# A change to a kernel

A Trainium2 kernel in raw Bass. Each change is traced through the code before it is run; then its result is given, and at the end why.

## The inputs

From the reference program:

~~~python
D_MODEL = 1024
BATCH = 1
SEQ = 512
DEPTH = 2
N_A = DEPTH // 2
N_B = DEPTH - N_A
DIFF_HEADS = 8
DIFF_HEAD_DIM = 64
DIFF_V_DIM = 2 * DIFF_HEAD_DIM
DIFF_QK_WIDTH = DIFF_HEADS * 2 * DIFF_HEAD_DIM
DIFF_V_WIDTH = DIFF_HEADS * DIFF_V_DIM
MLA_HEADS = 8
MLA_NOPE = 128
MLA_ROPE = 64
MLA_V = 128
Q_LORA = 384
KV_LORA = 256
D_FF = 4 * D_MODEL
ROPE_THETA = 10000.0
EPS = 1e-6
SUBLN_EPS = 1e-5
Q_BLOCK = 128
DEPTH_2 = 1
HEAD_DIM = 64
MIX_WIDTH = D_MODEL
GROUP_WIDTH = MIX_WIDTH // 4
CONV_WIDTH = 3
POOL_WINDOWS = (2, 4, 8, 16)
POOL_GROUP = GROUP_WIDTH // len(POOL_WINDOWS)
DSA_HEADS = GROUP_WIDTH // HEAD_DIM
IDX_HEADS = 8
IDX_DIM = 64
DSA_TOPK_MAX = 256
MOBA_HEADS = GROUP_WIDTH // HEAD_DIM
MOBA_BLOCK = 256
MOBA_TOPB_MAX = 3
REL_BUCKETS = 32
REL_MAX_DIST = 128
N_ATTN_HEADS = DSA_HEADS + MOBA_HEADS
D_FF_2 = -(-8 * D_MODEL // (3 * 256)) * 256
PLE_DIM = 256
MOBA_Q_BLOCK = 64
RMS_EPS = 1e-6
IN_COLS = sum(SPLIT_SIZES)
_drawn_inputs = setup_inputs
def setup_inputs(seed=0):
    out = dict(first_inputs(seed))
    for name, value in second_inputs(seed + 1).items():
        if name != "x":
            out[name + "_2"] = value
    return out
def setup_inputs(seed=0):
    import zlib
    import numpy as np
    out = dict(_drawn_inputs(seed))
    spreads = {}
    factors = {'lambda_q2': 8.0,
     'kv_in_norm_g': 7.063,
     'kv_norm_g': 7.062,
     'q_norm_g': 8.0,
     'pool_scale_2': 2.68,
     'g_ple_2': 23.573}
    for name, (base, spread) in spreads.items():
        noise = np.random.default_rng([zlib.crc32(name.encode()), seed]).standard_normal(out[name].shape)
        drawn = base * np.exp(spread * noise) if base else spread * noise
        out[name] = __import__('jax').numpy.asarray(drawn.astype(out[name].dtype))
    for name, factor in factors.items():
        out[name] = (out[name] * factor).astype(out[name].dtype)
    return out
~~~

## The kernel

This version passes the check below. Parts that the changes do not touch are left out, as marked.

~~~python
from contextlib import ExitStack
import numpy as np
import concourse.bass as bass
from concourse import mybir
F32 = mybir.dt.float32
F32R = mybir.dt.float32r
BF16 = mybir.dt.bfloat16
ALU = mybir.AluOpType
ACT = mybir.ActivationFunctionType
AX = mybir.AxisListType
P = 128
S = 512
QT = S // P
# ... lines 14 to 16 left out
HEADS = 8
# ... lines 18 to 27 left out
    at = 0
# ... lines 29 to 53 left out
SSQ = [sum(ADDED[:n]) for n in range(N_NORMS + 1)]
STATS = [n if n < 7 else n - 1 for n in range(N_NORMS)]
QKV_STEPS = range(5, 12)
# ... lines 57 to 62 stand in the diff
    return c is not None and c % 3 != 2
def score_banks(n):
    return 0 if n <= SWAP else 2
# ... lines 66 to 79 left out
QUARTERS = [slice(KD // 4 * 256 * j, KD // 4 * 256 * (j + 1)) for j in range(4)]
FIRST, SECOND = slice(0, KD // 2 * 256), slice(KD // 2 * 256, KD * 256)
# ... lines 82 to 84 left out
POOL_GROUPS = ((0, slice(0, 64), 0, 2), (0, slice(64, 128), 1, 4), (1, slice(0, 64), 2, 8), (1, slice(64, 128), 3, 16))
# ... lines 86 to 89 left out
    pair, par = jb // 2, jb % 2
# ... lines 91 to 109 left out
ROWLEN = P * QT * (QT + 1) // 2
# ... lines 111 to 113 left out
def build(nc, wst, xT, gains, cos, sin, ident_in, mask_in, lam, pT_in, tab_in, buckets_in, pool_w_in, pool_fix_in, outT):
    ctx = ExitStack()
    with ctx:
        def sem(name):
            return ctx.enter_context(nc.semaphore(name))
        base = [(nc.sbuf_base + 31) // 32 * 32]
        top = nc.sbuf_usable_end
        def at(name, shape, dt, offset):
            return nc.alloc_sbuf_tensor_at(name, shape, dt, offset=offset)
# ... lines 123 to 134 left out
        xb_at = base[0]
# ... lines 136 to 158 left out
        negmin = sb("negmin", [P, 2, 8])
        rowsum, rinv = sb("rowsum", [P, 2, 8]), sb("rinv", [P, 2, QT])
        coef2, eps_o = sb("coef2", [P, 2, QT]), sb("eps_o", [P, HEADS, QT])
# ... lines 162 to 172 stand in the diff
        mask_row = at("mask_row", [P, S], F32, G + 64 * K)
        whi.append(at("whi_late", [P, CHUNK], F32R, G + 16 * K))
        wlo.append(at("wlo_late", [P, CHUNK], F32R, G + 24 * K))
# ... lines 176 to 180 left out
        squares0 = at("squares0", [P, KD, S], F32, xb_at + 16 * K)
# ... lines 182 to 186 left out
        cq2, ck2 = (at(n, [P, 2, S], F32, G + (20 + 4 * j) * K) for j, n in enumerate(("cq2", "ck2")))
        cv = at("cv", [P, QT, 256], F32, G + 28 * K)
        dq2, dk2 = (at(n, [P, 2, S], F32, G + (32 + 4 * j) * K) for j, n in enumerate(("dq2", "dk2")))
# ... lines 190 to 243 left out
        ps = [ctx.enter_context(nc.psum_tensor(f"ps{b}", [P, S], F32)) for b in range(8)]
# ... lines 245 to 252 left out
        bank_free = [sem(f"bank_free{b}") for b in range(4)]
# ... lines 254 to 281 left out
        rope_done = sem("rope_done")
        lam_done = sem("lam_done")
        kr_zero = sem("kr_zero")
        lam_exp = sem("lam_exp")
        score_done = sem("score_done")
# ... lines 287 to 292 stand in the diff
        kr_full = sem("kr_full")
        mask_done = sem("mask_done")
        mask_row_done = sem("mask_row_done")
# ... lines 296 to 300 left out
        tr_done = sem("tr_done")
        ptc_done = sem("ptc_done")
        o_done = sem("o_done")
# ... lines 304 to 358 left out
        def _(sp):
# ... lines 360 to 363 left out
            def load_pairs(c0, c1):
                with sp.Fori(0, (c1 - c0) // 2) as i:
                    for s in range(2):
# ... lines 367 to 382 stand in the diff
                sp.dma_start(raw[0][:, QUARTERS[j]], wst[0][:, QUARTERS[j]])\
                    .then_inc(first_full[j] if j < 3 else raw_full[0], 16)
# ... lines 385 to 395 left out
            for dst, src in consts:
                sp.dma_start(dst, src).then_inc(const_loaded, 16)
            for c in range(2, 6):
                load(c, c % 2)
            stage_diff(0)
            stage_diff(1)
            for c in range(6, 9):
                load(c, c % 2)
# ... lines 404 to 411 stand in the diff
            sp.wait_ge(rope_lo, 1)
            for hf in range(2):
                for row in (0, 64):
                    sp.dma_start(mla_kr[row + 32 * hf:row + 32 * hf + 32, :].bitcast(F32), k_eo_hi[0:32, hf, :].bitcast(F32))\
                        .then_inc(kr_full, 16)
                sp.dma_start(mla_kr_lo[32 * hf:32 * hf + 32, :].bitcast(F32), k_eo_lo[0:32, hf, :].bitcast(F32)).then_inc(kr_full, 16)
            sp.wait_ge(rope_lo, 5)
            for n in range(HEADS):
                tile = T["uq"] + 4 + n
                sp.wait_ge(bank_free[tile % 4], tile // 4 + 1)
                par, rows = n % 2, slice(32 * (n % 4), 32 * (n % 4) + 32)
# ... lines 423 to 425 left out
                for hf in range(2):
                    sp.dma_start(mla_qr[par][32 * hf:32 * hf + 32, :].bitcast(F32),
                                 qr_hi[2 * (n // 4) + hf][rows, :].bitcast(F32)).then_inc(mla_full[par], 16)
                    sp.dma_start(mla_qr[par][64 + 32 * hf:96 + 32 * hf, :].bitcast(F32),
                                 qr_lo[rows, 2 * (n // 4) + hf, :].bitcast(F32)).then_inc(mla_full[par], 16)
                if n >= 2:
                    sp.wait_ge(o_done, HEADS + n - 1)
# ... lines 433 to 458 left out
        def _(pe):
# ... lines 460 to 570 left out
            def broadcast(n, src=None):
                if src is None:
                    pe.wait_ge(rstd_t_done, n + 1)
                    src = rstd_t[:, 4 * n:4 * n + 4]
# ... lines 575 to 597 left out
            def mlp(stage, norm, xhi, xlo, hhi, hlo, x0, hid0, rows=False):
                c, t = C[stage], T[stage]
                def one_round(r, first):
                    for u in range(4):
# ... lines 602 to 606 left out
                        features((c + u) % 2, c + u + 8 * r, t + 2 * u, xhi, xlo, per=16, i=r, hook=hook,
                                 fresh=(xh_done, xl_done, x0) if first and u == 0 else None)
# ... lines 609 to 622 left out
            tokens(c % 2, c + 2, T["qkv"] + 4, xa_hi, xa_lo)
            for u in (3, 4):
                features((c + u) % 2, c + u, T["qkv"] + 2 * u, xa_hi, xa_lo)
# ... lines 626 to 632 stand in the diff
                elif (n, i) == (SWAP + 1, 0):
                    for comp in range(2):
                        pe.wait_ge(bank_free[2 + comp], CHUNK_USE[8] + 1)
# ... lines 636 to 646 stand in the diff
                w_hi, w_lo = (w[c % 2][:, :].rearrange("p (k m) -> p k m", k=KD) for w in (whi, wlo))
                b = CHUNK_BANKS[c] + u
                if 0 in halves:
                    pe.wait_ge(bank_free[b], CHUNK_USE[c])
                    if c == SWAP + 6:
                        pe.wait_ge(score_free[u], 4 * (SWAP + 1))
                for half in halves:
                    if is_rope(c):
                        m = slice(u * P, u * P + P)
# ... lines 656 to 658 left out
                    else:
                        q = slice((2 * u + half) * P, (2 * u + half + 1) * P)
# ... lines 661 to 665 left out
            def transposes(src, ready, n, part=range(QT), turned=False, into=PT):
                for j in part:
# ... lines 668 to 677 left out
                    mm.then_inc(tr_done, 1)
            def weighted(src, vals, head, n, taken):
# ... lines 680 to 686 left out
                mm.then_inc(o_done, 1)
# ... lines 688 to 697 left out
            def diff_weighted(n):
                if n % 2 == 0:
                    c = 3 * (n // 2) + 2
                    for u in range(2):
                        pe.wait_ge(bank_free[CHUNK_BANKS[c] + u], CHUNK_USE[c] + 1)
                weighted(pT[n % 2], v_tok, n, n, oc_done)
            def diff_step(n):
                c = head_chunk(n)
                if n == SWAP:
                    diff_scores(n + 1, 0)
                qkv_part(c, 0, (0, 1))
                diff_transposes(n, (0, 1, 2))
                if n != SWAP:
                    diff_scores(n + 1, 0)
                diff_transposes(n, (3,))
                qkv_part(c, 1, (0,))
                diff_scores(n + 1, 1)
# ... lines 715 to 723 stand in the diff
                if ks[0] == 0 and 0 in tiles:
                    if u == 1:
                        pe.wait_ge(wo_half, 1)
# ... lines 727 to 734 left out
                for a in tiles:
                    for k in ks:
                        m = slice(a * P, a * P + P)
# ... lines 738 to 810 left out
            for q in range(QT):
                for half in range(2):
                    tt = t + 8 + 2 * q + half
                    bank_ready(tt)
                    for k in range(2):
                        rows, cols = slice(q * P, q * P + P), slice(512 * half, 512 * half + 512)
# ... lines 817 to 835 left out
            def mla_weighted(par, n):
# ... lines 837 to 843 left out
                mm.then_inc(o_done, 1)
# ... lines 845 to 894 left out
            def index_scores(i):
                for hd in range(IDX_HEADS):
# ... lines 897 to 902 left out
                    rows = slice(64 * (hd % 2), 64 * (hd % 2) + 64)
                    pe.matmul(ps[tt % 4][:, 0:P * (i + 1)], iq[rows, hd // 2, P * i:P * i + P],
                              (ik_iw, ik_odd)[hd % 2][rows, 0:P * (i + 1)], start=True, stop=True).then_inc(tile_done, 1)
            def scores2(pair, tiles):
                jobs = (2 * pair, 2 * pair + 1)
                for i in tiles:
# ... lines 909 to 913 left out
                    for jb in jobs:
                        q, k, _, hd = JOBS[jb]
                        rows = slice(64 * (hd % 2), 64 * (hd % 2) + 64)
# ... lines 917 to 928 left out
            def weighted2(pair):
# ... lines 930 to 941 left out
                mm.then_inc(o_done, 1)
# ... lines 943 to 1030 left out
        def _(act):
            def hi(c0, j, t_before):
# ... lines 1033 to 1036 left out
                act.activation(whi[slot][:, :], raw[slot][:, :], ACT.Copy).then_inc(whi_done, 1)
            def bank_out(t, per=0, i=0):
                act.wait_ge(bank_free[t % 4], t // 4 + 1 + (per // 4) * i)
            def x_hi(dst, src, scale):
                act.activation(dst, src, ACT.Copy, scale=scale).then_inc(xh_done, 1)
# ... lines 1042 to 1060 left out
            act.activation(whi[1][:, FIRST], raw[1][:, FIRST], ACT.Copy).then_inc(first_hi, 1)
            square0(ORDER0[1])
            act.wait_ge(raw_full[1], 16)
            act.activation(whi[1][:, SECOND], raw[1][:, SECOND], ACT.Copy).then_inc(whi_done, 1)
# ... lines 1065 to 1068 left out
            def take_v(c, u):
                b = CHUNK_BANKS[c] + u
                act.wait_ge(tile_done, 2 * c + u + 1)
                for half in range(2):
                    q = 2 * u + half
# ... lines 1074 to 1086 stand in the diff
                    j = 4 * comp + i
                    act.wait_ge(nm_done, 8 * n + 2 * i + comp + 1)
                    if i == 0 and comp == 0 and n >= 2:
                        act.wait_ge(tr_done, 4 * (n - 1))
                    act.activation(probs[par][:, comp, OFF[i]:OFF[i] + P * (i + 1)], ps[banks + comp][:, 0:P * (i + 1)],
                                   ACT.Exp, bias=negmin[:, par, j:j + 1], scale=-1.0,
                                   accum_out=rowsum[:, par, j:j + 1]).then_inc(score_free[comp], 1)
            def copy_pT(pT, par, n, part=range(QT), src=PT):
                for j in part:
                    i = TR_ORDER[j]
                    act.wait_ge(tr_done, 4 * n + TR_BANK[j])
                    if j == 0 and not (isinstance(n, int) and n < 2):
                        act.wait_ge(o_done, n - 1)
                    act.activation(pT[par][:, OFF[i]:OFF[i] + P * (i + 1)], src[i],
                                   ACT.Copy).then_inc(ptc_done, 1)
            def diff_copy_o(par, n):
                act.wait_ge(o_done, n + 1)
                if not (isinstance(n, int) and n < 2):
                    act.wait_ge(ot_done, n - 1)
                act.activation(o_raw[par][:, :, :].rearrange("p a b -> p (a b)"), O_PS[:, :],
                               ACT.Copy).then_inc(oc_done, 1)
# ... lines 1108 to 1110 left out
                act.activation(o_sq[:, :], o_raw[par][:, :, :].rearrange("p a b -> p (a b)"), ACT.Square).then_inc(sqo_done, 1)
            def head_hi(dst, n, n0, scale):
                act.wait_ge(ot_done, n0 + n + 1)
                act.activation(dst[:, n, :], OT[:, :], ACT.Copy, scale=scale).then_inc(xh_done, 1)
            def diff_step(n):
                c = head_chunk(n)
                if n >= 2:
                    head_hi(xb_hi, n - 2, 0, gsub[:, 0:1])
                if c is not None:
                    hi(c + 1, 0, 2 * c)
                elif n == HEADS - 2:
                    hi(C["wo_a"] + 1, 0, T["wo_a"])
                if n == HEADS - 2:
                    copy_pT(pT, n % 2, n, (0, 1, 2))
                    diff_exp(n + 1, 0)
                    copy_pT(pT, n % 2, n, (3,))
                elif n >= 0:
                    copy_pT(pT, n % 2, n)
                values = c is not None and not is_rope(c)
# ... lines 1130 to 1140 left out
                        take_v(c, 1)
                diff_exp(n + 1, 2)
                if n < 0:
# ... lines 1144 to 1149 stand in the diff
                diff_step(n)
            diff_square(0, HEADS - 2)
            c = C["wo_a"] + 2
            act.wait_ge(raw_full[c % 2], 16 * (c // 2 + 1))
            act.activation(whi[2][:, :], raw[c % 2][:, :], ACT.Copy).then_inc(whi_done, 1)
            copy_pT(pT, 1, HEADS - 1, src=PT_LAST)
# ... lines 1156 to 1159 left out
            def residual(stage, dst, gname, ahead=False):
                c, t = C[stage], T[stage]
                for u in range(4):
                    if u >= 3 * ahead:
                        hi(c + u + 1, 0, t + 2 * u)
                    if ahead and u == 1:
                        hi(c + 3, 0, t + 4)
# ... lines 1167 to 1169 left out
            def mlp(stage, hhi, dst, gname, rows=False):
                c, t = C[stage], T[stage]
                def one_round(r, first, last):
                    for u in range(4):
# ... lines 1174 to 1177 left out
                        if first and u == 2 and rows:
                            act.wait_ge(rows_mm, 1)
                            act.activation(bias_rows[0:HEADS, :], ps[PT0][0:HEADS, 0:ROWS], ACT.Copy).then_inc(rows_done, 1)
# ... lines 1181 to 1212 left out
            act.wait_ge(rope_done, 9)
            act.activation(k_eo_hi[0:32, :, :], k_eo[0:32, :, :], ACT.Copy).then_inc(rope_hi, 1)
# ... lines 1215 to 1229 left out
            for u in range(3):
                hi(c + u + 1, 0, t + 4 * u)
                if u < 2:
                    act.wait_ge(rope_done, 10 + u)
                    for j in (2 * u, 2 * u + 1):
                        act.activation(qr_hi[j][:, :], qr_eo[:, j, :], ACT.Copy).then_inc(rope_hi, 1)
            def mla_exp(par, n, tiles=range(QT)):
                for i in tiles:
                    b = (T["mla"] + i) % 4
                    act.wait_ge(nm_done, NM_DIFF + 4 * n + i + 1)
                    if i == 0 and not (isinstance(n, int) and n < 2):
                        act.wait_ge(tr_done, 4 * (HEADS + n - 1))
# ... lines 1242 to 1244 left out
            def mla_copy_pT(par, n):
                for j, i in enumerate(TR_ORDER):
                    act.wait_ge(tr_done, 4 * (HEADS + n) + TR_BANK[j])
                    if j == 0 and not (isinstance(n, int) and n < 2):
                        act.wait_ge(o_done, HEADS + n - 1)
                    act.activation(mla_pT[par][:, 0:i + 1, P * i:P * i + P],
                                   PT[i].rearrange("p (a b) -> p a b", a=i + 1),
                                   ACT.Copy).then_inc(ptc_done, 1)
            def mla_hi(par, n):
                act.wait_ge(o_done, HEADS + n + 1)
# ... lines 1255 to 1289 left out
            def exp2(pair, tiles):
                for i in tiles:
                    for jb in (2 * pair, 2 * pair + 1):
                        b, buf = T_JOB[jb][i] % 4, probs2[PROBS2[jb]]
                        act.wait_ge(nm_done, NM_MLA + 8 * pair + 2 * i + jb % 2 + 1)
                        if i == 0 and PROBS2_LAST[jb] is not None:
                            act.wait_ge(tr_done, 4 * (2 * HEADS + PROBS2_LAST[jb] + 1))
# ... lines 1297 to 1371 left out
            def half_high(c, half, t_before):
                act.wait_ge(raw_full[c % 2], 16 * (c // 2 + 1))
                act.wait_ge(tile_done, t_before)
                part, made = ((FIRST, half_hi), (SECOND, whi_done))[half]
                act.activation(whi[c % 2][:, part], raw[c % 2][:, part], ACT.Copy).then_inc(made, 1)
            def onto_residual(gname, n0, stage):
                def part(k):
                    done, order = (res_dve, RES_DVE) if k in RES_DVE else (res_pool, RES_POOL)
                    act.wait_ge(done, len(order) * n0 + order.index(k) + 1)
                    x_hi(xb_hi[:, k, :], h[:, k, :], g(gname, k))
# ... lines 1382 to 1402 left out
            def take_rstd(n):
                act.wait_ge(bc_done, n + 1)
                act.activation(rstd_f[:, :], BC[:, :], ACT.Copy).then_inc(rstd_f_done, 1)
            def gate_up(r, n):
                c, t = C[f"gu{r}"], T[f"gu{r}"]
                def pair(i, first=False):
                    for s in range(2):
# ... lines 1410 to 1422 left out
                        act.activation(xa_hi[:, 2 * i + s, :], hid_t[:, s, :], ACT.Copy).then_inc(hid_hi, 1)
# ... lines 1424 to 1463 left out
        def _(dve):
            def lo(c, slot):
                dve.wait_ge(whi_done, c + 1)
                dve.tensor_tensor(wlo[slot][:, :], raw[slot][:, :], whi[slot][:, :].bitcast(F32),
                                  ALU.subtract).then_inc(wlo_done, 1)
            def x_lo(dst, src, scale, dst_hi, n):
                dve.wait_ge(xh_done, n + 1)
                dve.scalar_tensor_tensor(out=dst, in0=src, scalar=scale, in1=dst_hi.bitcast(F32),
                                         op0=ALU.mult, op1=ALU.subtract).then_inc(xl_done, 1)
            def sum_squares(squares, n):
                dve.wait_ge(sq_done, SQ[n] + KD)
                dve.tensor_tensor(squares[:, 0:4, :], squares[:, 0:4, :], squares[:, 4:8, :], ALU.add).then_inc(ssq_done, 1)
                dve.wait_ge(ssq_done, SSQ[n] + 1)
                dve.tensor_tensor(squares[:, 0:2, :], squares[:, 0:2, :], squares[:, 2:4, :], ALU.add).then_inc(ssq_done, 1)
                dve.wait_ge(ssq_done, SSQ[n] + 2)
                dve.tensor_tensor(ssq[:, :], squares[:, 0, :], squares[:, 1, :], ALU.add).then_inc(ssq_done, 1)
            def lo_halves(c, halves=(0, 1), first_hi_part=None):
# ... lines 1481 to 1484 left out
                for half in halves:
                    part, made = ((FIRST, half_lo), (SECOND, wlo_done))[half]
                    dve.tensor_tensor(wlo[c % 2][:, part], raw[c % 2][:, part], whi[c % 2][:, part].bitcast(F32),
                                      ALU.subtract).then_inc(made, 1)
# ... lines 1489 to 1491 left out
            def mean_square(n, dim):
                dve.wait_ge(stat_done, STATS[n] + 1)
                dve.tensor_scalar(ms_t[:, 4 * n:4 * n + 4], STAT[:, 0:QT], 1.0 / dim, EPS, ALU.mult, ALU.add).then_inc(ms_done, 1)
            def take_rstd(n, dst=None):
                dve.wait_ge(bc_done, n + 1)
                dve.tensor_copy((rstd_f if dst is None else dst)[:, :], BC[:, :]).then_inc(rstd_f_done, 1)
# ... lines 1498 to 1503 left out
            def first_parts(slot, part, hi_done, n, made):
                dve.wait_ge(hi_done, n)
                dve.tensor_tensor(wlo[slot][:, part], raw[slot][:, part], whi[slot][:, part].bitcast(F32),
                                  ALU.subtract).then_inc(made, 1)
# ... lines 1508 to 1519 left out
            for j in range(3):
# ... lines 1521 to 1524 left out
                dve.tensor_tensor(squares0[:, 0:2, :], squares0[:, 0:2, :], squares0[:, more:more + 2, :],
                                  ALU.add).then_inc(ssq_done, 1)
            dve.wait_ge(ssq_done, SSQ[0] + 3)
            dve.tensor_tensor(ssq[:, :], squares0[:, 0, :], squares0[:, 1, :], ALU.add).then_inc(ssq_done, 1)
            dve.wait_ge(const_loaded, 16 * len(consts))
            for j in range(2):
                dve.tensor_tensor_reduce(out=lam_in[:, 2 * j, :], in0=lam_in[:, 2 * j, :],
                                         in1=lam_in[:, 2 * j + 1, :], scale=1.0, scalar=0.0, op0=ALU.mult,
                                         op1=ALU.add, accum_out=lam_ab[:, j:j + 1]).then_inc(lam_done, 1)
            dve.wait_ge(lam_exp, 1)
            dve.scalar_tensor_tensor(out=neg_lam[:, :], in0=lam_ab[:, 3:4], scalar=-LAMBDA_INIT, in1=lam_ab[:, 2:3],
                                     op0=ALU.add, op1=ALU.subtract).then_inc(dve_const, 1)
# ... lines 1537 to 1539 left out
            def rope(t, dst1, dst2, cos_n, sin_n, rope_tmp, n_before, per=0, i=0):
                be, bo = ps[t % 4], ps[(t + 1) % 4]
                tile_ready(t + 1, per, i)
                if not (isinstance(n_before, int) and n_before < 1):
                    dve.wait_ge(rope_done, n_before)
# ... lines 1545 to 1549 left out
            lo(2, 0)
            take_rstd(0)
            def tables(cos_n, sin_n, scale, n_before):
                for dst, src in ((cos_n, cos_t), (sin_n, sin_t)):
                    dve.scalar_tensor_tensor(out=dst[:, :], in0=src[:, :], scalar=scale, in1=rstd_f[:, :],
                                             op0=ALU.mult, op1=ALU.mult).then_inc(table_done, 1)
                dve.wait_ge(table_done, n_before + 2)
            tables(cos_r, sin_r, 1.0, 0)
            dve.memset(mask_row[:, 0:S - P], 0.0).then_inc(mask_row_done, 1)
# ... lines 1559 to 1588 stand in the diff
                    b, w = ps[score_banks(n) + comp], P * (i + 1)
                    dve.wait_ge(score_done, 8 * n + 2 * i + comp + 1)
                    dve.tensor_tensor_reduce(out=b[:, 0:w], in0=b[:, 0:w], in1=mask_row[:, S - w:S], scale=-DIFF_SCALE,
                                             scalar=3e38, op0=ALU.add, op1=ALU.min, accum_out=negmin[:, n % 2, j:j + 1])\
                       .then_inc(nm_done, 1)
            def diff_coefs(n):
                par = n % 2
                s1, s2 = rowsum[:, par, 0:QT], rowsum[:, par, QT:2 * QT]
                for comp in range(2):
                    dve.wait_ge(score_free[comp], 4 * n + 4)
# ... lines 1599 to 1605 left out
            def diff_combine(n):
                par = n % 2
                for i in TR_ORDER:
                    w = slice(OFF[i], OFF[i] + P * (i + 1))
                    dve.scalar_tensor_tensor(out=probs[par][:, 0, w], in0=probs[par][:, 1, w],
                                             scalar=coef2[:, par, i:i + 1], in1=probs[par][:, 0, w],
                                             op0=ALU.mult, op1=ALU.add).then_inc(a_done, 1)
            def diff_mean_square(n):
# ... lines 1614 to 1617 left out
                dve.scalar_tensor_tensor(out=o_ms[:, :], in0=o_ss[:, :], scalar=1.0 / P, in1=eps_o[:, n, :],
                                         op0=ALU.mult, op1=ALU.add).then_inc(oms_done, 1)
            def head_lo(dst, dst_hi, n, x0, scale):
                dve.wait_ge(xh_done, x0 + n + 1)
                dve.scalar_tensor_tensor(out=dst[:, n, :], in0=OT[:, :], scalar=scale,
                                         in1=dst_hi[:, n, :].bitcast(F32),
                                         op0=ALU.mult, op1=ALU.subtract).then_inc(xl_done, 1)
            def diff_step(n):
# ... lines 1626 to 1629 left out
                if c is not None:
                    lo(c + 1, (c + 1) % 2)
# ... lines 1632 to 1635 left out
                if is_rope(c):
                    rope_part(c, 0)
                if n < HEADS - 1:
                    for i in range(3):
                        diff_min(n + 1, i)
                if is_rope(c):
# ... lines 1642 to 1647 stand in the diff
                diff_step(n)
            def lo_half(part, done):
                dve.tensor_tensor(wlo[1][:, part], raw[1][:, part], whi[1][:, part].bitcast(F32),
                                  ALU.subtract).then_inc(done, 1)
# ... lines 1652 to 1662 left out
            lo_half(SECOND, wlo_done)
            diff_min(n + 1, 3)
            n = HEADS - 1
# ... lines 1666 to 1672 stand in the diff
            for n in (HEADS - 2, HEADS - 1):
                head_lo(xb_lo, xb_hi, n, X["diff_o"], gsub[:, 0:1])
            def residual(stage, dst, dst_hi, gname, x0, ahead=False, banks=(None,) * KD):
                c, t = C[stage], T[stage]
                for u in range(4):
                    if u >= 3 * ahead:
                        lo(c + u + 1, (c + u + 1) % 2)
                    if ahead and u == 1:
                        lo(c + 3, (c + 3) % 2)
                    for a in range(2):
                        add_residual(2 * u + a, t + 2 * u + a, bank=banks[2 * u + a])
                    for a in range(2):
                        k = 2 * u + a
                        x_lo(dst[:, k, :], h[:, k, :], gname(k), dst_hi[:, k, :], x0 + k)
            def add_residual(k, t, per=0, i=0, bank=None):
                tile_ready(t, per, i)
                dve.tensor_tensor(h[:, k, :], ps[t % 4 if bank is None else bank][:, :], h[:, k, :],
                                  ALU.add).then_inc(bank_free[t % 4], 1)
# ... lines 1691 to 1782 left out
            def mla_min(par, n, tiles):
                for i in tiles:
# ... lines 1785 to 1787 left out
                    dve.tensor_tensor_reduce(out=b[:, 0:w], in0=b[:, 0:w], in1=mask_row[:, S - w:S], scale=1.0, scalar=3e38,
                                             op0=ALU.add, op1=ALU.min, accum_out=negmin[:, par, i:i + 1]).then_inc(nm_done, 1)
# ... lines 1790 to 1823 left out
            dve.tensor_scalar(ms_t[:, 24:28], pairs[:, :, 0], 1.0 / D, EPS, ALU.mult, ALU.add).then_inc(ms_done, 1)
# ... lines 1825 to 1851 left out
            def index_sum(i):
                row = idx_score[:, IDX_OFF[i]:IDX_OFF[i] + P * (i + 1)]
                for hd in range(IDX_HEADS):
                    j, tt = IDX_HEADS * (i - 1) + hd, T_IDX[i] + hd
                    src = idx_relu[:, j % 2, 0:P * (i + 1)]
# ... lines 1857 to 1914 left out
            def pool_mean(j):
                a, rows, src, w = POOL_GROUPS[j]
# ... lines 1917 to 2000 left out
            def onto_residual(n, gname, gnext, x0, n0, c_next):
                for k in (KD - 2, KD - 1):
                    dve.wait_ge(sq_done, SQ[n] + k + 1)
                    dve.wait_ge(ssq_done, SSQ[n] + k - 1)
                    dve.tensor_tensor(ssq[:, :], ssq[:, :], squares2[:, k, :], ALU.add).then_inc(ssq_done, 1)
# ... lines 2006 to 2009 left out
                def add(k):
                    dve.wait_ge(branch_done, KD * n0 + k + 1)
                    dve.tensor_tensor(h[:, k, :], h[:, k, :], branch[:, k, :], ALU.add).then_inc(res_dve, 1)
# ... lines 2013 to 2080 left out
            def add_gated(k):
                dve.wait_ge(gated_done, k + 1)
                dve.tensor_tensor(h[:, k, :], h[:, k, :], projected[:, k, :], ALU.add).then_inc(y_done, 1)
# ... lines 2084 to 2111 left out
            for j, half in enumerate(HALVES):
# ... lines 2113 to 2120 left out
                dve.tensor_tensor(h[:, k, half], h[:, k, half], projected[:, k, half], ALU.add).then_inc(y_done, 1)
        @block.gpsimd
        def _(pool):
            def square_tile(src, k, n):
                if k == 0:
                    pool.tensor_tensor(ssq[:, :], src, src, ALU.mult).then_inc(sq_done, 1)
                else:
                    if k >= 2:
                        pool.wait_ge(ssq_done, SSQ[n] + k - 1)
                    pool.tensor_tensor(sq_tmp[:, :], src, src, ALU.mult).then_inc(sq_done, 1)
                    pool.wait_ge(sq_done, SQ[n] + k + 1)
                    pool.tensor_tensor(ssq[:, :], ssq[:, :], sq_tmp[:, :], ALU.add).then_inc(ssq_done, 1)
# ... lines 2133 to 2135 left out
            def add_squares(squares, n, last=KD):
                for k in range(1, last):
# ... lines 2138 to 2140 left out
                    pool.tensor_tensor(ssq[:, :], squares[:, 0, :] if k == 1 else ssq[:, :], squares[:, k, :],
                                       ALU.add).then_inc(ssq_done, 1)
# ... lines 2143 to 2145 left out
            def rope(t, dst1, dst2, rope_tmp, per=0, i=0):
                b = (t + 1) % 4
                pool.wait_ge(bank_free[b], (t + 1) // 4 + 1 + (per // 4) * i)
# ... lines 2149 to 2158 stand in the diff
                pool.wait_ge(oc_done, n + 1)
                if square:
# ... lines 2161 to 2169 left out
            for n in range(HEADS - 1):
                if n >= 1:
                    diff_norm((n - 1) % 2, n - 1)
                if is_rope(head_chunk(n)):
# ... lines 2174 to 2210 left out
            for k in range(1, KD):
# ... lines 2212 to 2214 left out
                for sums, src in ((ssq, squares), (sq_tmp, squares_g)):
                    pool.tensor_tensor(sums[:, :], src[:, 0, :] if k == 1 else sums[:, :], src[:, k, :],
                                       ALU.add).then_inc(ssq_done, 1)
            rstd(6)
            rstd(7)
            for c in range(*POOL_LO):
# ... lines 2221 to 2223 left out
                pool.tensor_tensor(wlo[c % 2][:, :], raw[c % 2][:, :], whi[c % 2][:, :].bitcast(F32),
                                   ALU.subtract).then_inc(wlo_done, 1)
            def window(dst, src, shift, low):
                pool.tensor_tensor(dst[:, low:PAD + S], src[:, low:PAD + S], src[:, low - shift:PAD + S - shift],
                                   ALU.add).then_inc(pool_s_done, 1)
# ... lines 2229 to 2234 left out
            for a, windows in ((0, ((0, 1, 1), (1, 2, 3))), (1, ((2, 1, 1), (3, 2, 3), (2, 4, 7), (3, 8, 15)))):
                tt = T_PROJ[4 + a]
                pool.wait_ge(bank_free[tt % 4], tt // 4 + 1)
                src = pool_v[:, a, :]
                for dst, shift, low in windows:
# ... lines 2240 to 2242 left out
                    src = pool_s[dst]
# ... lines 2244 to 2249 left out
            def onto_residual(n0, n):
                for k in RES_POOL:
                    pool.wait_ge(branch_done, KD * n0 + k + 1)
                    pool.tensor_tensor(h[:, k, :], h[:, k, :], branch[:, k, :], ALU.add).then_inc(res_pool, 1)
# ... lines 2254 to 2256 left out
            def gate_up(r, n):
                t = T[f"gu{r}"]
                def pair(i):
                    for s in range(2):
# ... lines 2261 to 2268 left out
                        pool.tensor_tensor(xa_lo[:, 2 * i + s, :], hid_t[:, s, :],
                                           xa_hi[:, 2 * i + s, :].bitcast(F32), ALU.subtract).then_inc(hid_lo, 1)
# ... lines 2271 to 2296 left out
        for part in range(2):
# ... lines 2298 to 2309 left out
    for part in range(2):
# ... lines 2311 to 2313 left out
    for part in range(2):
# ... lines 2315 to 2318 left out
    at = dict(a_in=0, a_c=256, a_b=512, pv=768, cq=1024, ck=1280, cv=1536, iq=1792, ik=2304, iw=2368, dq=2376, dk=2632, dv=2888)
# ... lines 2320 to 2362 left out
    for a, rows, _, w in POOL_GROUPS:
        out[rows, a, :] = w / np.minimum(np.arange(PAD) + 1, w)
    return out.reshape(P, -1)
def pool_blocks(w):
    out = np.zeros((P, 2, P), w.dtype)
    for j in range(4):
        rows = slice(64 * (j % 2), 64 * (j % 2) + 64)
# ... lines 2370 to 2392 left out
~~~

## The check

Each version is built for the chip and then run in the instruction-level simulator with its race detector on. The run must end, and the outputs must be finite and agree with the reference within bounds. A version can fail by a data race, a semaphore race, a deadlock, NaN or inf, wrong values, a read of memory that it has not written, or a refusal by the build. The simulator fills memory that was never written with NaN and refuses most reads of bytes that still belong to an earlier tile.

## Change 1, to the kernel above

~~~diff
--- before.py
+++ after.py
@@ -57,6 +57,8 @@
 CHUNK_BANKS = (0, 2, 0, 2, 0, 2, 2, 2, 2, 0, 0, 0)
 CHUNK_USE = [CHUNK_BANKS[:c].count(CHUNK_BANKS[c]) for c in range(12)]
 SWAP = QKV_STEPS[CHUNK_BANKS[5:].index(0)] - 6
+QK_HI, QK_LO = (0, 4, 4, 8), (8, 12, 8, 12)
+STAGED = 16 * 12
 def head_chunk(n):
     return 6 + n if 6 + n in QKV_STEPS else None
 def is_rope(c):
@@ -162,11 +164,13 @@
         o_ss, o_ms, o_rstd = (sb(n, [P, QT]) for n in ("o_ss", "o_ms", "o_rstd"))
         G = base[0]
         K = 1024
-        qk_raw = [at(f"qk_raw{j}", [P, 2, 2, S], F32, xb_at + (16 + 8 * j) * K) for j in range(2)]
+        qk = at("qk", [P, 16, S], F32, xb_at)
+        qk_r = at("qk_r", [P, 16, S], F32R, xb_at)
         v_tok = at("v_tok", [P, QT, D], F32, G)
-        stage = [at(f"stage{s}", [P, 2, S], F32, G + (16 + 4 * s) * K) for s in range(2)]
+        stage = [at(f"stage{s}", [P, 4, S], F32R, G + o * K) for s, o in enumerate((16, 44))]
+        stage_lo = [at(f"stage_lo{s}", [P, S], F32R, G + o * K) for s, o in enumerate((62, 52))]
         probs = [at(f"probs{s}", [P, 2, ROWLEN], F32, G + (24 + 10 * s) * K) for s in range(2)]
-        pT = [at(f"pT{s}", [P, ROWLEN], F32, G + (44 + 5 * s) * K) for s in range(2)]
+        pT = [at(f"pT{s}", [P, ROWLEN], F32, G + (29 + 10 * s) * K) for s in range(2)]
         o_raw = [at(f"o_raw{s}", [P, QT, P], F32, G + (54 + 2 * s) * K) for s in range(2)]
         cos_r, sin_r = (at(n, [P, S], F32, G + (58 + 2 * j) * K) for j, n in enumerate(("cos_r", "sin_r")))
         rope_even, rope_odd = at("rope_even", [P, S], F32, rstd_at), at("rope_odd", [P, S], F32, sq_at + 2 * K)
@@ -287,6 +291,9 @@
         score_free = [sem(f"score_free{c}") for c in range(2)]
         rope_hi = sem("rope_hi")
         stage_full = [sem(f"stage_full{s}") for s in range(2)]
+        rope_odd_done = sem("rope_odd_done")
+        qk_hi_done = sem("qk_hi_done")
+        qk_lo_done = sem("qk_lo_done")
         mla_full = [sem(f"mla_full{s}") for s in range(2)]
         v_full = [sem(f"v_full{s}") for s in range(2)]
         rope_lo = sem("rope_lo")
@@ -367,16 +374,36 @@
                         load(c0 + s + 2 * i, (c0 + s) % 2)
                 if (c1 - c0) % 2:
                     load(c1 - 1, (c1 - 1) % 2)
-            def stage_diff(n):
+            def stage_diff(n, what="qk"):
                 pair, par = n // 2, n % 2
-                sp.wait_ge(rope_done, 2 * pair + 2)
-                if pair:
+                hi, lo = QK_HI[pair], QK_LO[pair]
+                def part(slots, comp, own, hf, src):
+                    rows = 64 * (comp if own else 1 - comp) + 32 * hf
+                    from_rows = slice(32 * (2 * par + comp), 32 * (2 * par + comp) + 32)
+                    dst = stage_lo[par][rows:rows + 32, :] if slots is None else stage[par][rows:rows + 32, slots, :]
+                    sp.dma_start(dst.bitcast(F32), qk[from_rows, src, :]).then_inc(stage_full[par], 16)
+                if pair and "q" in what:
                     sp.wait_ge(score_done, 8 * (n - 1))
-                for comp in range(2):
-                    for hf in range(2):
-                        rows = slice(32 * (2 * par + comp), 32 * (2 * par + comp) + 32)
-                        sp.dma_start(stage[par][64 * comp + 32 * hf:64 * comp + 32 * hf + 32, :, :],
-                                     qk_raw[pair % 2][rows, hf, :, :]).then_inc(stage_full[par], 16)
+                if what != "k":
+                    sp.wait_ge(qk_lo_done, 2 * pair + len(what))
+                else:
+                    sp.wait_ge(qk_hi_done, 2 * pair + 2)
+                for own in (True, False):
+                    if what == "k" and not own:
+                        sp.wait_ge(qk_lo_done, 2 * pair + 2)
+                    for comp in range(2):
+                        for hf in range(2):
+                            q, k = hi + 2 * hf, (hi if own else lo) + 2 * hf + 1
+                            if what == "qk":
+                                part(slice(2 * comp, 2 * comp + 2), comp, own, hf, slice(q, k + 1, k - q))
+                            elif what == "q":
+                                part(2 * comp, comp, own, hf, q)
+                            else:
+                                part(2 * comp + 1, comp, own, hf, k)
+                if "q" in what:
+                    for comp in range(2):
+                        for hf in range(2):
+                            part(None, comp, True, hf, lo + 2 * hf)
             def load_x(i):
                 sp.dma_start(h[:, 2 * i:2 * i + 2, :], x_view[:, 2 * i:2 * i + 2, :]).then_inc(x_loaded[i], 16)
             def load_quarter(j):
@@ -404,8 +431,9 @@
             for n in range(2, 6):
                 stage_diff(n)
                 load(n + 7, (n + 7) % 2)
+            stage_diff(6, "q")
             load(13, 1)
-            stage_diff(6)
+            stage_diff(6, "k")
             stage_diff(7)
             load_pairs(14, C["dkv"] + 2)
             load_pairs(C["dkv"] + 2, C["wo_b"] + 2)
@@ -626,7 +654,7 @@
             def diff_scores(n, i):
                 banks = score_banks(n)
                 if i == 0:
-                    pe.wait_ge(stage_full[n % 2], 64 * (n // 2 + 1))
+                    pe.wait_ge(stage_full[n % 2], STAGED * (n // 2 + 1) + (16 * 8 if n == 6 else 0))
                 if (n, i) == (0, 0):
                     for comp in range(2):
                         pe.wait_ge(bank_free[comp], CHUNK_USE[4] + 1)
@@ -636,11 +664,14 @@
                 else:
                     for comp in range(2):
                         pe.wait_ge(score_free[comp], 4 * n + i)
-                q = slice(P * i, P * i + P)
+                q, w = slice(P * i, P * i + P), max(P * (i + 1), 2 * P)
+                st = stage[n % 2]
+                for comp in range(2):
+                    pe.matmul(ps[banks + comp][:, 0:w], st[:, 2 * comp, q], st[:, 2 * comp + 1, 0:w], start=True, stop=False)
                 for comp in range(2):
                     rows = slice(64 * comp, 64 * comp + 64)
-                    pe.matmul(ps[banks + comp][:, 0:P * (i + 1)], stage[n % 2][rows, 0, q],
-                              stage[n % 2][rows, 1, 0:P * (i + 1)], start=True, stop=True).then_inc(score_done, 1)
+                    pe.matmul(ps[banks + comp][:, 0:w], stage_lo[n % 2][rows, q], st[rows, 2 * comp + 1, 0:w],
+                              start=False, stop=True).then_inc(score_done, 1)
             def qkv_part(c, u, halves):
                 if u == 0 and 0 in halves:
                     pe.wait_ge(wlo_done, c + 1)
@@ -715,9 +746,9 @@
                 qkv_part(c, 1, (1,))
                 diff_scores(n + 1, 2)
                 diff_weighted(n)
-                diff_scores(n + 1, 3)
                 if n >= 1:
                     turn(o_raw[(n - 1) % 2], n - 1, X["diff_o"] + n - 1)
+                diff_scores(n + 1, 3)
             def out_part(u, ks, tiles=(0, 1)):
                 c, t, slot = C["wo_a"] + u, T["wo_a"] + 2 * u, (0, 1, 2)[u]
                 w_hi, w_lo = (w[slot][:, :].rearrange("p (k m) -> p k m", k=KD) for w in (whi, wlo))
@@ -1074,13 +1105,25 @@
                     ins = act.activation(v_tok[:, q, 256 * (c // 3):256 * (c // 3) + 256],
                                          ps[b][:, 256 * half:256 * half + 256], ACT.Copy, scale=rstd_t[:, q:q + 1])
                 ins.then_inc(bank_free[b], 1)
+            def qk_high(pair, s):
+                act.wait_ge(rope_done, 2 * pair + s + 1)
+                act.wait_ge(rope_odd_done, 2 * pair + s + 1)
+                if pair >= 2:
+                    for par in range(2):
+                        act.wait_ge(stage_full[par], STAGED * pair)
+                both = lambda at0: slice(at0 + s, at0 + s + 3, 2)
+                act.activation(qk_r[:, both(QK_HI[pair]), :], qk[:, both(QK_LO[pair]), :], ACT.Copy).then_inc(qk_hi_done, 1)
             hi(2, 0, 2)
             hi(3, 0, 4)
             act.wait_ge(rstd_t_done, 1)
             for u in range(2):
                 take_v(2, u)
             hi(4, 0, 6)
+            for s in range(2):
+                qk_high(0, s)
             hi(5, 0, 8)
+            for s in range(2):
+                qk_high(1, s)
             def diff_exp(n, i):
                 par, banks = n % 2, score_banks(n)
                 for comp in range(2):
@@ -1144,6 +1187,8 @@
                     take_v(c, 1)
                 else:
                     diff_copy_o(n % 2, n)
+                if n >= 0 and is_rope(c):
+                    qk_high(c // 3, c % 3)
                 diff_exp(n + 1, 3)
             act.wait_ge(dve_const, 4)
             for n in range(-1, HEADS - 1):
@@ -1559,30 +1604,42 @@
             dve.tensor_scalar(mask_row[:, S - P:S], mask[:, :], -1.0, None, ALU.mult).then_inc(mask_row_done, 1)
             def rope_part(c, u):
                 pair, s = c // 3, c % 3
-                b, raw_qk = CHUNK_BANKS[c] + u, qk_raw[pair % 2]
+                b, x0, x1 = CHUNK_BANKS[c] + u, QK_LO[pair] + s, QK_LO[pair] + 2 + s
                 if u == 0:
                     if 2 * pair + s:
                         dve.wait_ge(rope_done, 2 * pair + s)
+                        dve.wait_ge(rope_odd_done, 2 * pair + s)
                     if pair >= 2 and s == 0:
                         for par in range(2):
-                            dve.wait_ge(stage_full[par], 64 * (pair - 1))
+                            dve.wait_ge(stage_full[par], STAGED * (pair - 1))
                 tile_ready(2 * c + u)
                 if u == 0:
-                    dve.tensor_tensor(raw_qk[:, 0, s, :], ps[b][:, :], cos_r[:, :], ALU.mult)
+                    dve.tensor_tensor(qk[:, x0, :], ps[b][:, :], cos_r[:, :], ALU.mult)
                     dve.tensor_tensor(rope_odd[:, :], ps[b][:, :], sin_r[:, :], ALU.mult).then_inc(bank_free[b], 1)
                 else:
                     dve.tensor_tensor(rope_even[:, :], ps[b][:, :], sin_r[:, :], ALU.mult)
-                    dve.tensor_tensor(raw_qk[:, 1, s, :], ps[b][:, :], cos_r[:, :], ALU.mult).then_inc(bank_free[b], 1)
+                    dve.tensor_tensor(qk[:, x1, :], ps[b][:, :], cos_r[:, :], ALU.mult).then_inc(bank_free[b], 1)
+                    for j in range(2):
+                        dve.wait_ge(bank_free[CHUNK_BANKS[c] + j], CHUNK_USE[c] + 1)
+                    dve.tensor_tensor(qk[:, x1, :], qk[:, x1, :], rope_odd[:, :], ALU.add).then_inc(rope_odd_done, 1)
+            def qk_low(pair, s):
+                dve.wait_ge(qk_hi_done, 2 * pair + s + 1)
+                both = lambda at0: slice(at0 + s, at0 + s + 3, 2)
+                dve.tensor_tensor(qk_r[:, both(QK_LO[pair]), :], qk[:, both(QK_LO[pair]), :], qk[:, both(QK_HI[pair]), :],
+                                  ALU.subtract).then_inc(qk_lo_done, 1)
             for c in (0, 1):
                 for u in range(2):
                     rope_part(c, u)
             lo(3, 1)
             lo(4, 0)
+            for s in range(2):
+                qk_low(0, s)
             for u in range(2):
                 rope_part(3, u)
             lo(5, 1)
             for u in range(2):
                 rope_part(4, u)
+            qk_low(1, 0)
             def diff_min(n, i):
                 for comp in range(2):
                     j = 4 * comp + i
@@ -1642,6 +1699,10 @@
                     rope_part(c, 1)
                 if n < HEADS - 1:
                     diff_min(n + 1, 3)
+                if n < 0:
+                    qk_low(1, 1)
+                elif is_rope(c):
+                    qk_low(c // 3, c % 3)
             dve.wait_ge(dve_const, 4)
             dve.wait_ge(mask_row_done, 2)
             for n in range(-1, HEADS - 2):
@@ -1666,7 +1727,7 @@
             diff_coefs(n)
             diff_combine(n)
             diff_mean_square(n - 1)
-            dve.wait_ge(tr_done, 4 * n)
+            dve.wait_ge(o_done, n)
             dve.wait_ge(whi_done, C["wo_a"] + 3)
             dve.tensor_tensor(wlo[2][:, :], raw[0][:, :], whi[2][:, :].bitcast(F32), ALU.subtract).then_inc(wlo_done, 1)
             diff_mean_square(n)
@@ -2149,10 +2210,9 @@
                 pool.tensor_tensor(dst1, dst1, rope_tmp[:, 0, :], ALU.subtract)
                 pool.tensor_tensor(dst2, dst2, rope_tmp[:, 1, :], ALU.add).then_inc(rope_done, 1)
             def rope_add(c):
-                raw_qk, s, b = qk_raw[c // 3 % 2], c % 3, CHUNK_BANKS[c] + 1
+                b, x0 = CHUNK_BANKS[c] + 1, QK_LO[c // 3] + c % 3
                 pool.wait_ge(bank_free[b], CHUNK_USE[c] + 1)
-                pool.tensor_tensor(raw_qk[:, 0, s, :], raw_qk[:, 0, s, :], rope_even[:, :], ALU.subtract)
-                pool.tensor_tensor(raw_qk[:, 1, s, :], raw_qk[:, 1, s, :], rope_odd[:, :], ALU.add).then_inc(rope_done, 1)
+                pool.tensor_tensor(qk[:, x0, :], qk[:, x0, :], rope_even[:, :], ALU.subtract).then_inc(rope_done, 1)
             for c in (0, 1, 3, 4):
                 rope_add(c)
             def diff_norm(par, n, square=True):
~~~

### Trace

1. The diff, in order.
   - Constants: QK_HI (0,4,4,8), QK_LO (8,12,8,12), STAGED 192.
   - SBUF: qk/qk_r at xb_at, stage as four F32R slots, stage_lo, pT moved to G+29K and G+39K.
   - Semaphores: rope_odd_done, qk_hi_done, qk_lo_done.
   - SP: stage_diff rewritten, head 6 split around load(13).
   - PE: new stage_full targets, two matmuls per score, width at least 256, turn moved ahead of diff_scores(n+1, 3).
   - ACT: qk_high.
   - DVE: rope_part onto qk with its own odd add, qk_low, and the wlo[2] wait moved from tr_done to o_done.
   - Pool: rope_add does only the even half.

2. Space. qk is 16·2 KiB, so xb_at+0..32K; the old buffers took 16..32K. In G: v_tok 0..16, stage0 16..24, probs 24..34 and 34..44, stage1 44..52, stage_lo1 52..54, o_raw 54..58, cos_r/sin_r 58..62, stage_lo0 62..64, mask_row from 64. The only overlap among these is pT0 29..34 and pT1 39..44, each lying on component 1 of its own probs buffer. Earlier owners of 44..54 and 62..64 are in omitted lines.

3. Does copy_pT destroy component 1 before it is used? diff_combine reads probs[par][:, 1, w] and writes component 0, incrementing a_done per tile in TR_ORDER. The copy waits `tr_done, 4 * n + TR_BANK[j]` and writes only OFF[i], the same segment. The transpose reads the combine's result, though its wait is in omitted lines. The other segments are disjoint.

4. Does exp of head n+1 overwrite pT of head n-1 before PE reads it? The printed wait tr_done 4n does not cover that read. However, ACT's step n-1 runs `diff_copy_o(n % 2, n)` in its else branch for every step from 0 up, and that waits o_done n. Exp(n+1, 0) comes a step later on the same FIFO engine. Head 2: copy_o(0) in step 0 waited o_done 1, and exp(2,0) is in step 1. That closes it.

5. wlo_late is G+24..32K, over probs0 and the first 3 KiB of pT0. With n = 7 the new `dve.wait_ge(o_done, n)` means heads 0..6 are weighted, and head 6 is the last user of pT0. DVE has already passed diff_mean_square(6), so weighted(6) cannot be waiting for this instruction. whi_late covers stage0, last read by scores(6), which precede the exp(7) work ACT has done.

6. Values. LO+s holds the even half and LO+2+s the odd half (s=0 q, s=1 k). `both` picks at0+s and at0+s+2; for at0=12, s=1 that is 13 and 15. In stage, own rows get (q hi, k hi) and the other rows (q hi, k lo). `slice(q, k + 1, k - q)` gives exactly q and k: own step 1; pair 3, other, step 5 (8, 13). The K=128 matmul gives qhi·khi + qhi·klo, and stage_lo adds qlo·khi from rows 64·comp. Only lo·lo is missing.

7. Counts. "qk" is 8+4 DMAs = 192. Head 6: "q" 12, "k" 8, so 320; 3·192+320 = 896, and PE waits 192·4+128 = 896. Head 7: 768 on stage_full[1]. Can a later stage's increments satisfy an earlier wait? Stage 2 waits score_done 8, which needs PE to have seen stage_full[0] ≥ 192; stage 3 waits 16, stage 6 waits 40. Each stage starts only after its predecessor in the same slot is full.

8. rope_part. x1 is written with an increment on bank_free[b+1], rope_odd with one on bank_free[b]. Both are waited with `CHUNK_USE[c] + 1` before the odd add. Next trip, rope_odd_done 2·pair+s covers reuse of rope_odd and rope_done covers rope_even. Pool waits for the last product of u=1, and DVE is strict FIFO, so x0 and rope_even are covered. Of the final add and subtraction, Pool's touches x0 only, DVE's x1 only.

9. qk_high waits for both rope semaphores, qk_low waits qk_hi_done, and the DMA waits qk_lo_done (for k hi of head 6, qk_hi_done 8). The in-place subtraction uses the same element order for input and output. "q" of head 6 waits 6+1 = 7, which is pair 3, s=0.

10. Slot reuse. Pair 2 LO over pair 0 LO: stage_full ≥ 192 on both. Pair 2 HI over pair 1 HI: 384. Pair 3 LO over pair 1 LO: 384. Pair 3 HI (8..11) over pair 2 LO: 576. All match stages 0..1, 2..3, 2..3 and 4..5.

11. head_hi writes xb_hi slots 0..3 in steps 2..5 and slot 4 in step 6. If xb_hi is at xb_at (omitted), slots 0..3 held pair 0 HI, free since stages 0 and 1, and slots 4..7 held pair 2 HI, whose readers finished at the 576 wait in ACT step 3. The old qk_raw[0] held pair 2 at 16..24K while head 0 was written, so the head buffers cannot have started there.

12. Deadlock in step 0? ACT's qk_high(2,0) waits stage 3 full. That waits score_done 16, hence PE scores(1,3). Those need score_free 7, given by exp(1,2), which ACT issues before qk_high. PE first runs weighted(0), fed by copies ACT has already made, and there is no turn at n=0. load(9) before stage 3 needs chunk 7's low part, at the start of DVE step 0. DVE runs diff_min(1,3) before qk_low(2,0), so exp(1,3) is fed too.

13. Step 3: qk_high(3,0) needs stage 5, score_done 32, which PE reaches at the end of step 2. Step 4: qk_low(3,1) feeds stage 6 "k" for PE step 5. load(13) needs chunk 11's low part, early in DVE step 4, and its first use is ACT step 6. No cycle.

14. Prologue: hi(4), qk_high(0,·), hi(5), qk_high(1,·) on ACT; lo(4), qk_low(0,·), rope 3, lo(5), rope 4, qk_low(1,0) on DVE. lo(5) needs only hi(5), which precedes qk_high(1,0). qk_high(1,1) needs rope 4, which needs lo(4) and take_v(2), both earlier. It runs through.

15. The moved turn: turn(n-1) needs the norm of head n-1. Pool runs it before rope_add in step n. The place of DVE's diff_mean_square(n-1) in a step is omitted; the tail prints coefs, combine, mean square, and if it came after diff_min(n+1, 3) the move would deadlock. The printed lines do not show that.

16. Legality. Score width 256 at i=0 stays within a bank, and staged k columns exist to 512. Groups of the two components are in different banks, each start=True then False. Row bases 0 and 64 match between stage_lo and stage. F32R slots are filled through F32 bitcasts from values already written as F32R. GpSimd touches no PSUM.

17. Weighing: no printed line gives a fault. The riskiest access is exp writing over pT in component 1, closed by diff_copy_o's `act.wait_ge(o_done, n + 1)`. What remains is the omitted owners of the new addresses and the omitted DVE order. The forecast is a pass.

Verdict before the run: it passes the check (chance of passing: 80 in 100).

### Result

The version read memory that it had not written, or went out of bounds.

~~~text
RuntimeError: Attempt to read data for sbuf tensor qk_91 (id: 48) accessed memory that's potentially conflicting with
  - qk_r_92 (line 124, 
~~~

## Trying a fix

The message, cut after `(line 124, `, refuses a read through `qk_91` of bytes that conflict with `qk_r_92`. The change allocates `qk` and `qk_r` as two tensors over the same 32 KiB at `xb_at`. The rope products enter through `qk`, but `qk_high` writes the high parts through `qk_r`, so those bytes then belong to `qk_r`. `qk_low` next reads `qk[:, both(QK_HI[pair]), :]`, the other tensor; its semaphore wait cannot change the owner. `qk_low` repeats the slip: it writes the low parts through `qk_r`, and `stage_diff` fetches both parts through `qk`. One repair is to give the bytes one tensor and keep the rounding F32R write. Bitcasting the two outputs mends every reader at once, with fewer edits than bitcasting each read.

~~~diff
--- before.py
+++ after.py
@@ -166,5 +166,4 @@
         K = 1024
         qk = at("qk", [P, 16, S], F32, xb_at)
-        qk_r = at("qk_r", [P, 16, S], F32R, xb_at)
         v_tok = at("v_tok", [P, QT, D], F32, G)
         stage = [at(f"stage{s}", [P, 4, S], F32R, G + o * K) for s, o in enumerate((16, 44))]
@@ -1113,5 +1112,6 @@
                         act.wait_ge(stage_full[par], STAGED * pair)
                 both = lambda at0: slice(at0 + s, at0 + s + 3, 2)
-                act.activation(qk_r[:, both(QK_HI[pair]), :], qk[:, both(QK_LO[pair]), :], ACT.Copy).then_inc(qk_hi_done, 1)
+                act.activation(qk[:, both(QK_HI[pair]), :].bitcast(F32R), qk[:, both(QK_LO[pair]), :],
+                               ACT.Copy).then_inc(qk_hi_done, 1)
             hi(2, 0, 2)
             hi(3, 0, 4)
@@ -1626,5 +1626,5 @@
                 dve.wait_ge(qk_hi_done, 2 * pair + s + 1)
                 both = lambda at0: slice(at0 + s, at0 + s + 3, 2)
-                dve.tensor_tensor(qk_r[:, both(QK_LO[pair]), :], qk[:, both(QK_LO[pair]), :], qk[:, both(QK_HI[pair]), :],
+                dve.tensor_tensor(qk[:, both(QK_LO[pair]), :].bitcast(F32R), qk[:, both(QK_LO[pair]), :], qk[:, both(QK_HI[pair]), :],
                                   ALU.subtract).then_inc(qk_lo_done, 1)
             for c in (0, 1):
~~~

All writes and reads of the staged halves now name `qk`, so the owner conflict goes, while the outputs keep their F32R rounding. Addresses, counts and semaphores are unchanged. The printed kernel bitcasts F32R to F32; the reverse direction has the same element size and should build. The remaining risk is a fault hidden behind this early stop: the omitted owners around `xb_at`, `pT` lying over `probs`, or the moved `turn`. A pass is the likelier outcome. Chance of passing: 82 in 100.

The patched version failed with a data race.

~~~text
RaceCondition: Single-core race (core 0)
WRITE(xb_58) without proper synchronization with prior op READ(qk_91) that updates stage_full1 to 592, but this WRITE only waited on stage_full1 >= 576. The prior op is SDMA packets on HWDGE queue of SP (qSPDynamicHW) engines 0,1,2,3,4,5,6,7,8,9,10,11,12,13,14,15 (#122 on engine 0).
Prior Instruction I-343 :  SP DMACopy wait:S[qk_lo_done]>=8 out=[dt.float32@stage1_94_set:[[2048, 32], [1, 1024]]] in=[dt.float32@qk_91_set+528384:[[8192, 32], [1, 1024]]] queue=qSPDynamicHW mode=Copy oob_is_err=True cce_op=AluOpType.bypass single_packet=False ant_dge_precooked=False  update:S[stage_full1]+=16
[cut]
~~~

### A second try, on top of the first

The first fault is gone; a race that it hid now shows. The message is cut after the prior instruction. That DMA takes `stage_full1` from 576 to 592, so it is the first of stage 7. Its offset 528384 is 64·8192 + 8·512: partition 64, slots 8 and 9, pair 3's high half. The writing side owns `xb`, waited only for 576, and is likely head 4: head n probably fills slots 2n and 2n + 1. `head_hi(xb_hi, n - 2, ...)` writes head 4 in ACT step 6 before any exp of head 7. Nothing printed orders that after stage 7; `QK_HI` placing pair 3 at 8 set it off. The repair must wait for all of stage 7, 4·192 = 768, before that write; `head_lo` follows through `xh_done`.

~~~diff
--- before.py
+++ after.py
@@ -1158,4 +1158,6 @@
             def diff_step(n):
                 c = head_chunk(n)
+                if n == HEADS - 2:
+                    act.wait_ge(stage_full[1], STAGED * 4)
                 if n >= 2:
                     head_hi(xb_hi, n - 2, 0, gsub[:, 0:1])
~~~

All 12 DMAs of stage 7 then end before head 4 is written, and nothing later increments `stage_full[1]`. Stage 7 needs `score_done` 48, `qk_lo_done` 8 and the load before it, all fed by steps up to 4, so the wait closes no cycle. Heads 5 to 7 are written after exp of head 7, which already follows 768. The inferred layout of `xb` and any further hidden fault remain the risk; a pass is likelier. Chance of passing: 80 in 100.

The patched version passed the check.

The pass confirms the patch: the bitcasts give each read its writer's name, and the wait closes the race; the patched version was not run on a chip. The run of the first try met the race with the bitcasts alone. The wait cures the race and keeps ACT step 6 from overlapping an unfinished stage 7; the bitcasts leave addresses and order as they were and only quiet the check. The first try's "with fewer edits than bitcasting each read" does not hold: by the printed lines only two reads, that of the high half in `qk_low` and the source in `part`, would have needed to go through a bitcast of `qk_r`. The layout of `xb` and "Heads 5 to 7 are written after exp of head 7" rest partly on left-out lines.

## Why change 1 failed

Two rules decide. By the check's statement and the first message, most reads under one tensor's name of bytes last written under another's are refused. Before the change, `qk_raw` was both written and read under its own name. By the code, the refused read on a chip would find the bytes just written, ordered by `qk_hi_done` and `qk_lo_done`, so only the checker objects to it. No chip run is shown.

The second rule is that a write over bytes that a DMA reads has to be ordered after that DMA. Waiting for stage 5 does not cover stage 7. Before the change, pair 3 lay in `qk_raw[1]`, at 24..32K, which are slots 12 to 15 now. Its placing kept it off slots 8 and 9, which held pair 2 until stage 5. That race concerns the order of the accesses and not the names, so it is no mere objection of the checker.

The trace in hindsight. Step 9 fell short: "qk_high waits for both rope semaphores, qk_low waits qk_hi_done". It checked the order of the accesses and not the names. Step 2 counted `qk` as one 32 KiB area and did not set `qk_r` beside it as a second owner, although step 1 had listed "qk/qk_r at xb_at". The printed declarations, the write and the read, together with the stated refusal, were enough to show the first failure. Step 16 looked at the staged operands and also missed it. Step 17's "no printed line gives a fault" is therefore false.

Step 11 closes the head buffers under an assumed layout, with one slot of `xb_hi` per head from `xb_at`, and never places `xb_lo` against slots 8 to 15, which pair 3 uses. The first try's run showed the gap: a write to `xb` met stage 7's read of slots 8 and 9. That the write is head 4 in step 6 is an inference, which the pass of the patched version supports. The counts of steps 7 and 10 (192, 320, 896, 384, 576) hold on recount.

To carry over. When a change declares a second tensor over the bytes of a live one, follow each byte range from the name that writes it to the name that reads it; correct semaphores do not satisfy this checker, while a bitcast of the one tensor did. When a change moves data to other slots, order every later writer of those slots after all the accesses that still read that data, DMAs included.
